# A change to a kernel

A Trainium2 kernel in raw Bass for eight cores. Each change is traced through the code before it is run; then its result is given, and at the end why.

## The inputs

From the reference program:

~~~python
D_MODEL = 2048
BATCH = 4
SEQ = 2048
DEPTH = 1
DA_HEADS = 8
DA_HEAD_DIM = 64
D_ATTN = DA_HEADS * 2 * DA_HEAD_DIM
ROPE_THETA = 500000.0
ROT_DIM = DA_HEAD_DIM // 4
Q_BLOCK = 128
D_CONV = 1024
CONV_WIDTH = 31
NORM_EPS = 1e-6
SUBLN_EPS = 1e-5
LN_EPS = 1e-5
SPLITS = (D_ATTN, D_ATTN, D_ATTN, D_ATTN, 2 * D_CONV, D_CONV, D_MODEL, D_MODEL)
D_IN = D_ATTN * 4 + 2 * D_CONV + D_CONV + 2 * D_MODEL
kernel_name = 'hybrid_diffattn_conformer_gated_merge'
def setup_inputs(seed: int = 0) -> dict:
    key = jax.random.key(seed)
    ks = jax.random.split(key, 20)
    f32 = jnp.float32
    L = DEPTH
    def nrm(k, shape, scale):
        return jax.random.normal(k, shape, f32) * scale
    return {
        'x': jax.random.normal(ks[0], (BATCH, SEQ, D_MODEL), f32),
        'norm_pre_w': 1.0 + nrm(ks[1], (L, D_MODEL), 0.01),
        'w_in': nrm(ks[2], (L, D_MODEL, D_IN), D_MODEL ** -0.5),
        'lambda_q1': nrm(ks[3], (L, DA_HEAD_DIM), 0.1),
        'lambda_k1': nrm(ks[4], (L, DA_HEAD_DIM), 0.1),
        'lambda_q2': nrm(ks[5], (L, DA_HEAD_DIM), 0.1),
        'lambda_k2': nrm(ks[6], (L, DA_HEAD_DIM), 0.1),
        'subln_w': 1.0 + nrm(ks[7], (L, 2 * DA_HEAD_DIM), 0.01),
        'w_o_attn': nrm(ks[8], (L, D_ATTN, D_MODEL), D_ATTN ** -0.5),
        'b_glu': nrm(ks[9], (L, 2 * D_CONV), 0.01),
        'w_dw': nrm(ks[10], (L, CONV_WIDTH, D_CONV), CONV_WIDTH ** -0.5),
        'b_dw': nrm(ks[11], (L, D_CONV), 0.01),
        'ln_g': 1.0 + nrm(ks[12], (L, D_CONV), 0.01),
        'ln_b': nrm(ks[13], (L, D_CONV), 0.01),
        'w_pw2': nrm(ks[14], (L, D_CONV, D_MODEL), D_CONV ** -0.5),
        'b_pw2': nrm(ks[15], (L, D_MODEL), 0.01),
        'w_out': nrm(ks[16], (L, D_MODEL, D_MODEL), D_MODEL ** -0.5),
        'norm_post_w': 1.0 + nrm(ks[17], (L, D_MODEL), 0.01),
    }
~~~

## The kernel

This version passes the check below. Parts that the changes do not touch are left out, as marked.

~~~python
import math
from contextlib import ExitStack
import numpy as np
import ml_dtypes
import concourse.bass as bass
import concourse.mybir as mybir
from concourse.bass_utils import run_bass_kernel_spmd
F32 = mybir.dt.float32
BF16 = mybir.dt.bfloat16
I32 = mybir.dt.int32
AF = mybir.ActivationFunctionType
ALU = mybir.AluOpType
AX = mybir.AxisListType
D = 2048
S = 2048
NB = 4
DIN = 11264
C_Q, C_K, C_V, C_ZA, C_GLU, C_ZC, C_GA, C_GC = 0, 1024, 2048, 3072, 4096, 6144, 7168, 9216
LAM_INIT = 0.8 - 0.6 * math.exp(-0.3 * 0)
ROPE_THETA = 500000.0
CF_BGLU, CF_BDW, CF_LNG, CF_LNB, CF_BPW2, CF_WPRE, CF_SUBLN, CF_N = 0, 16, 24, 32, 40, 56, 72, 200
CW_N = 512
CB_ID, CB_TRI, CB_P32, CB_N = 0, 128, 256, 288
class Trk:
    ENG = ('pe', 'act', 'dve', 'pool', 'sp')
    def __init__(self, nc, es, sem, dsem):
        self.nc = nc
        self.es = es
        self.sem = sem
        self.cnt = {k: 0 for k in self.ENG}
        self.seen = {k: {} for k in self.ENG}
        self.prog = {k: [] for k in self.ENG}
        self.lastw = {}
        self.readers = {}
        self.dsem = dsem
        self.dcnt = {}
        self.pe_dirty = False
    def _wait(self, e, key, val):
        if self.seen[e].get(key, 0) >= val:
            return
        if key == e and val > self.cnt[e]:
            return
        self.seen[e][key] = val
        self.prog[e].append(('wait', key, val))
    def _deps(self, e, reads, writes):
        best = {}
# ... lines 47 to 58 left out
    def _record(self, tok, reads, writes):
        for r in reads:
            lst = self.readers.setdefault(r, [])
            for i, (k, v) in enumerate(lst):
                if k == tok[0]:
                    lst[i] = (k, max(v, tok[1]))
                    break
            else:
                lst.append(tok)
        for w in writes:
            self.lastw[w] = tok
            self.readers[w] = []
    def op(self, e, fn, reads=(), writes=(), sig=True):
        self._deps(e, reads, writes)
        if sig:
            self.cnt[e] += 1
            tok = (e, self.cnt[e])
            if e == 'pe':
                self.pe_dirty = False
        else:
            tok = (e, self.cnt[e] + 1)
            if e == 'pe':
                self.pe_dirty = True
        self.prog[e].append(('op', fn, sig))
        self._record(tok, reads, writes)
        return tok
    def dma(self, e, out, in_, reads=(), writes=(), key=None):
        assert key is not None
        if key not in self.dsem:
            self.dsem[key] = self.es.enter_context(self.nc.semaphore("d%d" % len(self.dsem)))
        self._deps(e, reads, writes)
        self.dcnt[key] = self.dcnt.get(key, 0) + 16
        self.prog[e].append(('dma', (out, in_), key))
        tok = (key, self.dcnt[key])
        self._record(tok, reads, writes)
        return tok
    def handover(self, olds, news):
        best = {}
        for o in olds:
            tk = self.lastw.get(o)
            toks = list(self.readers.get(o, ()))
            if tk is not None:
                toks.append(tk)
            for k, v in toks:
                best[k] = max(best.get(k, 0), v)
        for n in news:
            merged = dict(best)
            for k, v in self.readers.get(n, ()):
                merged[k] = max(merged.get(k, 0), v)
            self.readers[n] = list(merged.items())
    def wait_all_dma(self, e, keys):
        for k in keys:
            self._wait(e, k, self.dcnt[k])
# ... lines 112 to 135 left out
    def run(self, e, eng):
        sem = self.sem[e]
        for it in self.prog[e]:
            if it[0] == 'wait':
                k = it[1]
                eng.wait_ge(self.sem[k] if k in self.sem else self.dsem[k], it[2])
            elif it[0] == 'op':
                ins = it[1](eng)
                if it[2]:
                    ins.then_inc(sem, 1)
            else:
                eng.dma_start(out=it[1][0], in_=it[1][1]).then_inc(self.dsem[it[2]], 16)
def emit(nc, half_d, progs):
    for t in progs:
        t.check()
    def run(e, eng):
        half = eng.value_load(half_d[0:1, 0:1])
        with eng.If(half < 1):
            progs[0].run(e, eng)
        with eng.Else():
            progs[1].run(e, eng)
    with nc.Block() as block:
        @block.tensor
        def _(eng):
            run('pe', eng)
        @block.scalar
        def _(eng):
            run('act', eng)
        @block.vector
        def _(eng):
            run('dve', eng)
        @block.gpsimd
        def _(eng):
            run('pool', eng)
        @block.sync
        def _(eng):
            run('sp', eng)
def panel_cols():
    def rng(c, n=256):
        return list(range(c, c + n))
    def dims(c, j):
        return [c + 64 * hc + 8 * jj + d for jj in (2 * j, 2 * j + 1) for hc in range(16) for d in range(8)]
    p = [rng(C_GLU + 128 * c, 128) + rng(C_GLU + 1024 + 128 * c, 128) for c in range(8)]
    p += [rng(C_ZA + 256 * g) for g in range(4)]
    p += [dims(C_Q, j) for j in range(4)] + [dims(C_K, j) for j in range(4)]
    p += [rng(C_V), rng(C_V + 256), rng(C_ZC), rng(C_V + 512), rng(C_V + 768), rng(C_ZC + 256), rng(C_ZC + 512), rng(C_ZC + 768)]
    for k in range(8):
        p += [rng(C_GA + 256 * k), rng(C_GC + 256 * k)]
    return p
P_GLU, P_ZA, P_Q0, P_Q, P_K0, P_K, P_F = 0, 8, 12, 13, 16, 17, 28
P_V = (20, 21, 23, 24)
P_ZC = (22, 25, 26, 27)
LAST = {0: 2, 1: 2, 2: 3}
ND = 144
# ... lines 190 to 229 left out
def build():
    nc = bass.Bass("TRN2", target_bir_lowering=False)
    def dram(name, shape, dt, kind="ExternalInput"):
        return nc.dram_tensor(name, shape, dt, kind=kind).ap()
    half_d = dram("half", [1, 1], I32)
    io = {"xf": dram("xf", [S * D], F32),
          "xr": dram("xr", [1152, D], F32),
          "wp": dram("wp", [44, 128, 4096], F32),
          "wop": dram("wop", [8, 128, 4096], F32),
# ... lines 239 to 249 left out
    with es:
        ps = es.enter_context(nc.psum_tensor("ps", [128, 4096], F32))[:, :]
        sem = {k: es.enter_context(nc.semaphore("s_" + k)) for k in Trk.ENG}
        dsem = {}
        progs = []
        for half in range(2):
            with ExitStack() as mem:
                t = Trk(nc, es, sem, dsem)
                program(nc, t, Half(half), io, ps, mem)
                progs.append(t)
        emit(nc, half_d, progs)
    return nc
class Bump:
    def __init__(self, base, at=0):
        self.base, self.at = base, at
    def bf(self, n):
        v = self.base[:, self.at // 2:self.at // 2 + n]
        self.at += 2 * n
        return v
    def f32(self, n):
        v = self.base[:, self.at // 2:self.at // 2 + 2 * n].bitcast(F32)
        self.at += 4 * n
        return v
    def skip(self, n):
        self.at += n
        return self
def program(nc, t, H, io, ps, mem):
    NO, NH, NU, NX, HALO, NT, NK = H.no, H.nh, H.nu, H.nx, H.halo, H.nt, H.nk
    XM, FM = max(n for _, n in H.xg), max(n for _, n in H.fg)
    NG = len(H.fg)
    KG = H.kg
    half = H.half
    def sb(name, cols, dt):
        return mem.enter_context(nc.sbuf_tensor("%s%d" % (name, half), [128, cols], dt))[:, :]
    hTo_a = sb("hTo", 16 * NH, BF16)
    hTx_a = sb("hTx", 16 * NX, BF16) if NX else None
    wring = sb("wring", 16384, BF16)
    zoz_a = sb("zoz", NT * 1024, BF16)
    uT_a = sb("uT", 8 * NU, BF16)
    R1 = sb("R1", NH, F32)
    cfs = sb("cfs", CF_N + 2 + 17, F32)
    cbs = sb("cbs", CB_N, BF16)
    small = sb("small", 600, F32)
    r1 = sb("r1", 48640 if half == 0 else 38336, BF16)
    hTo = hTo_a.rearrange("p (a n) -> p a n", a=16)
    hTx = hTx_a.rearrange("p (a n) -> p a n", a=16) if NX else None
    uT = uT_a.rearrange("p (c n) -> p c n", c=8)
    zoz = zoz_a.rearrange("p (i n) -> p i n", i=NT)
    ident = cbs[:, CB_ID:CB_ID + 128]
    tri = cbs[:, CB_TRI:CB_TRI + 128]
    p32 = cbs[:, CB_P32:CB_P32 + 32]
    bglu = cfs[:, CF_BGLU:CF_BGLU + 16]
    bdw = cfs[:, CF_BDW:CF_BDW + 8]
    lng = cfs[:, CF_LNG:CF_LNG + 8]
    lnb = cfs[:, CF_LNB:CF_LNB + 8]
    bpw2 = cfs[:, CF_BPW2:CF_BPW2 + 16]
    wpre = cfs[:, CF_WPRE:CF_WPRE + 16]
    sublnw = cfs[:, CF_SUBLN:CF_SUBLN + 128]
    eps6 = cfs[:, CF_N:CF_N + 1]
    eps5 = cfs[:, CF_N + 1:CF_N + 2]
    neglam = cfs[:, CF_N + 2:CF_N + 3]
    bpw2x = cfs[:, CF_N + 3:CF_N + 19]
    rgrp = small[:, 0:9].rearrange("p (g i) -> p g i", g=3)
    rcol = small[:, 16:32]
    nt_v, nt_i, nt_a, nt_b = (small[:, 64 + 16 * k:80 + 16 * k] for k in range(4))
    lamt = small[:, 128:136]
    ssq2 = small[:, 136:145]
    sq2 = small[:, 145:154]
    rstd2 = small[:, 154:163]
    rsv = small[:, 164:324].rearrange("p (k b c) -> p k b c", k=40, b=2)
    ssqh = small[:, 324:396].rearrange("p (h i) -> p h i", h=8)
    rstdh = small[:, 396:468].rearrange("p (h i) -> p h i", h=8)
    onesf = small[:, 468:596]
    def bank(b, n=512, off=0):
        return ps[:, 512 * b + off:512 * b + off + n]
    def bank_bf(b):
        return ps[:, 512 * b:512 * b + 512].bitcast(BF16)
    m = Bump(r1)
    So = m.f32(NH)
    Sx = m.f32(NX) if NX else None
    So_end = m.at
    u4 = m.bf(4 * NU).rearrange("p (j n) -> p j n", j=4)
    wdg = [m.bf(1024).rearrange("p (k n) -> p k n", k=32) for k in range(2)]
    ysq = m.f32(FM)
    md = Bump(r1)
    dgx = [md.f32(128) for k in range(9)] if NX else []
    mq = Bump(r1, So_end)
    xsq = [mq.f32(4 * XM) for k in range(2)]
    m.at = max(m.at, mq.at)
    z_at = m.at
    ta = [m.f32(XM) for k in range(2)]
    tg_b = [m.f32(XM) for k in range(2)]
    mz = Bump(r1, z_at)
    zat = [mz.f32(512) for k in range(2)]
    assert mz.at <= m.at
    dg = [m.f32(128) for k in range(3)]
    rx_at = m.at
    xso = [m.f32(4 * 160).rearrange("p (a n) -> p a n", a=4) for k in range(4)] if NX else []
    Rx = Bump(r1, rx_at).f32(NX) if NX else None
    xs_at = m.at
    s1 = m.f32(NO)
    s2 = m.f32(NO)
    yT = m.f32(8 * NO).rearrange("p (c n) -> p c n", c=8)
    mx = Bump(r1, xs_at)
    xs = [mx.f32(4 * XM) for k in range(7)]
    assert mx.at <= m.at
    cw = m.f32(CW_N)
    w4v = cw[:, 0:256].rearrange("p (c k) -> p c k", c=8)
    lamv = cw[:, 256:512]
    m = Bump(r1, So_end)
    csb = m.f32(2 * FM)
    crs = m.f32(2 * FM)
    rp = [m.f32(2 * FM) for k in range(2)]
    kst = [m.bf(FM) for k in range(4)]
    m = Bump(r1)
    KT = [m.bf(128 * NK) for k in range(2)]
    QT = [m.bf(NO) for k in range(2)]
    VA = [m.bf(NK * 260).rearrange("p (m h e) -> p m h e", m=NK, h=2) for k in range(2)]
    ET = [m.bf(1024).rearrange("p (c n) -> p c n", c=2) for k in range(3)]
    osb = [m.f32(128 * NT).rearrange("p (i n) -> p i n", i=NT) for k in range(2)]
    accs = [m.f32(520)[:, 0:516].rearrange("p (b c n) -> p b c n", b=2, c=2) for k in range(4)]
    t0s = m.f32(256).rearrange("p (b n) -> p b n", b=2)
# ... lines 372 to 389 left out
    me = Bump(hTo_a)
    xr = [me.f32(D) for k in range(2)]
    ost = [me.f32(D), me.f32(D) if half == 0 else m.f32(D)]
    mu = Bump(uT_a)
    junkG = mu.bf(D)
    wvs = mu.f32(D)
    def load_panel(k, slot):
        dst = wring[:, 4096 * slot:4096 * (slot + 1)]
        for c in range(4):
            t.dma('pool', dst[:, 1024 * c:1024 * (c + 1)], io["wp"][k, :, 1024 * c:1024 * (c + 1)],
                  writes=[('W', slot, c)], key=('Wk', slot, c))
    loaded = set()
    def load_upto(k):
        for n in range(k + 1):
            if n < P_F and n not in loaded:
                loaded.add(n)
                load_panel(n, n % 4)
    def panel(k):
        load_upto(LAST.get(k, k + 3))
        slot = k % 4
        return (wring[:, 4096 * slot:4096 * (slot + 1)].rearrange("p (a n) -> p a n", a=16),
                [('W', slot, c) for c in range(4)])
    t.dma('act', cfs[:, 0:CF_N], io["cf"], writes=['cf'], key='cf')
    t.dma('act', cbs, io["cb"], writes=['cb'], key='cb')
    t.op('dve', lambda e: e.memset(small[:, 0:468], 0.0), writes=['small'])
    t.op('dve', lambda e: e.memset(onesf, 1.0 / 1024), writes=['onesf'])
    t.op('dve', lambda e: e.memset(eps6, 1e-6), writes=['eps6'])
    t.op('dve', lambda e: e.memset(eps5, 1e-5), writes=['eps5'])
    def lam_setup():
        for k in range(2):
            lv = lamv[:, 128 * k:128 * k + 64]
            t.op('dve', lambda e, k=k, lv=lv: e.tensor_tensor(out=lv, in0=lv, in1=lamv[:, 128 * k + 64:128 * k + 128], op=ALU.mult),
                 reads=['cw'], writes=[('lj', k)])
            t.op('dve', lambda e, k=k, lv=lv: e.tensor_reduce(out=lamt[:, k:k + 1], in_=lv, axis=AX.X, op=ALU.add),
                 reads=[('lj', k), 'small'], writes=[('lam', k)])
        t.op('act', lambda e: e.activation(out=lamt[:, 2:4], in_=lamt[:, 0:2], func=AF.Exp), reads=[('lam', 0), ('lam', 1)], writes=['lam2'])
        t.op('dve', lambda e: e.scalar_tensor_tensor(out=neglam, in0=lamt[:, 3:4], scalar=-LAM_INIT, in1=lamt[:, 2:3],
                                                     op0=ALU.add, op1=ALU.subtract), reads=['lam2'], writes=['neglam'])
    def rsqrt_ops(out, src, n, scale, eps, rd, wr):
        v, ti, a, b = nt_v[:, 0:n], nt_i[:, 0:n], nt_a[:, 0:n], nt_b[:, 0:n]
        f = [lambda: t.op('dve', lambda e: e.tensor_scalar(out=v, in0=src, scalar1=scale, scalar2=eps, op0=ALU.mult, op1=ALU.add),
                          reads=rd + ['small'], writes=['nt_v']),
             lambda: t.op('dve', lambda e: e.tensor_scalar(out=ti.bitcast(I32), in0=v.bitcast(I32), scalar1=1, scalar2=None,
                                                           op0=ALU.logical_shift_right), reads=['nt_v', 'small'], writes=['nt_i']),
             lambda: t.op('dve', lambda e: e.tensor_scalar(out=b, in0=v, scalar1=-0.5, scalar2=None, op0=ALU.mult),
                          reads=['nt_v', 'small'], writes=['nt_b']),
             lambda: t.op('dve', lambda e: e.tensor_scalar(out=out.bitcast(I32), in0=ti.bitcast(I32), scalar1=-1.0, scalar2=float(0x5f3759df),
                                                           op0=ALU.mult, op1=ALU.add), reads=['nt_i', 'small'], writes=wr)]
        step = [lambda: t.op('dve', lambda e: e.tensor_tensor(out=a, in0=out, in1=out, op=ALU.mult), reads=wr + ['small'], writes=['nt_a']),
                lambda: t.op('dve', lambda e: e.tensor_tensor(out=a, in0=a, in1=b, op=ALU.mult), reads=['nt_a', 'nt_b'], writes=['nt_a']),
                lambda: t.op('dve', lambda e: e.scalar_tensor_tensor(out=out, in0=a, scalar=1.5, in1=out, op0=ALU.add, op1=ALU.mult),
                             reads=['nt_a'] + wr, writes=wr)]
        return f + 3 * step
    def rsqrt(*a):
        for f in rsqrt_ops(*a):
            f()
    def piece(base, c, n, q, k):
        at = (base + c) * D + 512 * n * q
        return io["xf"][at:at + 512 * n].rearrange("(p a n) -> p a n", p=128, a=4)
    def x_load(idx):
        g, q = divmod(idx, 4)
        c, n = H.xg[g]
        t.dma('sp', xs[idx % 8][:, :, 0:n], piece(0, c, n, q, idx), writes=[('xs', idx % 8)], key=('xs', idx % 8))
    def xt_load(idx):
        g, q = divmod(idx, 4)
        c, n = H.xtg[g]
        t.dma('sp', xso[idx % 4], piece(NH, c, n, q, idx), writes=[('xso', idx % 4)], key=('xso', idx % 4))
    def x_half(xv, nm, q, n, dst, hn):
        if q % 2 == 0:
            t.op('dve', lambda e: e.tensor_tensor(out=dst, in0=xv, in1=wpre[:, 4 * q:4 * q + 4].unsqueeze(2).to_broadcast([128, 4, n]), op=ALU.mult),
                 reads=[nm, 'cf'], writes=[hn])
        else:
            for a in range(4):
                t.op('act', lambda e, a=a: e.activation(out=dst[:, a, :], in_=xv[:, a, :], func=AF.Copy, scale=wpre[:, 4 * q + a:4 * q + a + 1]),
                     reads=[nm, 'cf'], writes=[hn])
    def x_sum(xv, nm, q, sv, sn):
        t.op('dve', lambda e: e.tensor_tensor(out=xv[:, 0:2, :], in0=xv[:, 0:2, :], in1=xv[:, 2:4, :], op=ALU.add), reads=[nm], writes=[nm])
        if q == 0:
            t.op('dve', lambda e: e.tensor_tensor(out=sv, in0=xv[:, 0, :], in1=xv[:, 1, :], op=ALU.add), reads=[nm], writes=[sn])
        else:
            t.op('dve', lambda e: e.tensor_tensor(out=sv, in0=sv, in1=xv[:, 0, :], op=ALU.add), reads=[nm, sn], writes=[sn])
            t.op('dve', lambda e: e.tensor_tensor(out=sv, in0=sv, in1=xv[:, 1, :], op=ALU.add), reads=[nm, sn], writes=[sn])
    def own_half(idx):
        g, q = divmod(idx, 4)
        c, n = H.xg[g]
        x_half(xs[idx % 8][:, :, 0:n], ('xs', idx % 8), q, n, hTo[:, 4 * q:4 * q + 4, c:c + n], ('hTo', g, q))
    def own_sq(idx):
        n = H.xg[idx // 4][1]
        t.op('act', lambda e: e.activation(out=xsq[idx % 2][:, :, 0:n], in_=xs[idx % 8][:, :, 0:n], func=AF.Square),
             reads=[('xs', idx % 8)], writes=[('xsq', idx % 2)])
    def own_sum(idx):
        g, q = divmod(idx, 4)
        c, n = H.xg[g]
        x_sum(xsq[idx % 2][:, :, 0:n], ('xsq', idx % 2), q, So[:, c:c + n], ('So', g))
    def oth_half(idx):
        k, q = divmod(idx, 4)
        c, n = H.xtg[k]
        xv, nm = xso[idx % 4], ('xso', idx % 4)
        x_half(xv, nm, q, n, hTx[:, 4 * q:4 * q + 4, c:c + n], ('hTx', k, q))
        t.op('act', lambda e: e.activation(out=xv, in_=xv, func=AF.Square), reads=[nm], writes=[nm])
    def oth_sum(idx):
        k, q = divmod(idx, 4)
        c, n = H.xtg[k]
        x_sum(xso[idx % 4], ('xso', idx % 4), q, Sx[:, c:c + n], ('Sx', k))
    def halo_copy():
        t.op('dve', lambda e: e.tensor_copy(out=hTx[:, :, NX - 32:NX], in_=hTo[:, :, 0:32]), reads=[('hTo', 0, q) for q in range(4)],
             writes=[('hTx', 7, q) for q in range(4)])
        t.op('dve', lambda e: e.tensor_copy(out=Sx[:, NX - 32:NX], in_=So[:, 0:32]), reads=[('So', 0)], writes=[('Sx', 7)])
    own_res = [('hTo', g, q) for g in range(3) for q in range(4)]
    oth_res = [('hTx', k, q) for k in range(8) for q in range(4)] if NX else []
    own_r = [('R1', g) for g in range(3)]
    def sum_cols(srcs, rd):
        for i, sv in enumerate(srcs):
            t.op('pe', lambda e, i=i, sv=sv: e.matmul(bank(6, 1, i), lhsT=sv, rhs=onesf[:, 0:1], start=True, stop=True),
                 reads=['onesf'] + rd, writes=[('ps', 6)], sig=(i == len(srcs) - 1))
    def tiles_of(g):
        c, n = H.xg[g]
        return [c, c + 128, c + n - 128]
    def own_sums(g):
        sum_cols([So[:, c:c + 128] for c in tiles_of(g)], [('So', g)])
        rsqrt(rgrp[:, g, :], bank(6, 3), 3, 1024.0 / D, 1e-6, [('ps', 6)], [('rgrp', g)])
        for i in range(3):
            t.op('dve', lambda e, i=i: e.tensor_scalar(out=dg[i], in0=ident, scalar1=rgrp[:, g, i:i + 1], scalar2=1024.0, op0=ALU.mult, op1=ALU.mult),
                 reads=['cb', ('rgrp', g)], writes=[('dg', i)])
    def own_factors(g):
        c0, n = H.xg[g]
        for i, c in enumerate(tiles_of(g)):
            t.op('pe', lambda e, i=i, c=c: e.matmul(bank(7, 128, c - c0), lhsT=onesf, rhs=dg[i], start=True, stop=True),
                 reads=['onesf', ('dg', i)], writes=[('ps', 7)])
        t.op('act', lambda e: e.activation(out=R1[:, c0:c0 + n], in_=bank(7, n), func=AF.Copy), reads=[('ps', 7)], writes=[('R1', g)])
    def own_cols():
        sum_cols([So[:, HALO + 128 * i:HALO + 128 * i + 128] for i in range(NT)], [('So', g) for g in range(3)])
        rsqrt(rcol[:, NX // 128:NK], bank(6, NT), NT, 1024.0 / D, 1e-6, [('ps', 6)], ['rcolo'])
    def oth_sums():
        sum_cols([Sx[:, 128 * i:128 * i + 128] for i in range(9)], [('Sx', k) for k in range(8)])
        rsqrt(rcol[:, 0:9], bank(6, 9), 9, 1024.0 / D, 1e-6, [('ps', 6)], ['rcolx'])
    def oth_factors():
        for i in range(9):
            t.op('dve', lambda e, i=i: e.tensor_scalar(out=dgx[i], in0=ident, scalar1=rcol[:, i:i + 1], scalar2=1024.0, op0=ALU.mult, op1=ALU.mult),
                 reads=['cb', 'rcolx'], writes=[('dgx', i)])
    def oth_spread():
        for g in range(3):
            b = 7 - g
            for i in range(3):
                t.op('pe', lambda e, i=i, g=g, b=b: e.matmul(bank(b, 128, 128 * i), lhsT=onesf, rhs=dgx[3 * g + i], start=True, stop=True),
                     reads=['onesf', ('dgx', 3 * g + i)], writes=[('ps', b)], sig=(i == 2))
            t.op('act', lambda e, g=g, b=b: e.activation(out=Rx[:, 384 * g:384 * g + 384], in_=bank(b, 384), func=AF.Copy),
                 reads=[('ps', b)], writes=[('Rx', g)])
    gpar = {}
    def glu_mm(cc, g):
        w, rw = panel(P_GLU + cc)
        c, n = H.xg[g]
        par = len(gpar) % 2
        gpar[cc, g] = par
        for x in (1, 0):
            for dc in range(16):
                t.op('pe', lambda e, dc=dc, x=x: e.matmul(
                    bank(2 * par + x, n), lhsT=w[:, dc, 128 * x:128 * x + 128], rhs=hTo[:, dc, c:c + n],
                    start=(dc == 0), stop=(dc == 15)), reads=[rw[dc // 4], ('hTo', g, dc // 4)], writes=[('ps', 2 * par + x)], sig=(dc == 15))
    def glu_ev(cc, g):
        par = gpar[cc, g]
# ... lines 551 to 565 left out
    def shift_load(cc):
        v = io["usc"][cc].rearrange("(j c) n -> c j n", j=4)
        for i in range(4):
            tok = t.dma('sp', u4[32 * i:32 * i + 32, :, 0:NU - 3], v[:, :, i:i + NU - 3], reads=[('usc', cc)], writes=[('u4', i)], key='u4')
        for i in range(4):
            t.lastw[('u4', i)] = tok
    def wd_build(cc):
        t.op('dve', lambda e: e.tensor_tensor(
            out=wdg[cc % 2], in0=p32.unsqueeze(1).to_broadcast([128, 32, 32]),
            in1=w4v[:, cc, :].unsqueeze(2).to_broadcast([128, 32, 32]), op=ALU.mult),
            reads=['cb', 'cw'], writes=[('wdg', cc % 2)])
    ccnt = [0]
    def conv(cc):
        rd = [('wdg', cc % 2)] + [('u4', i) for i in range(4)]
# ... lines 580 to 611 left out
        def banks(b):
            return ps[:, 512 * b:512 * (b + NG)].rearrange("p (g n) -> p g n", g=NG)[:, :, 0:FM]
        def grp(v):
            return v.rearrange("p (g n) -> p g n", g=NG)
# ... lines 616 to 620 left out
    def stats_end():
        t.op('dve', lambda e: e.reciprocal(out=s2, in_=s2), reads=all_s2, writes=all_s2)
    def ln_epi(cc):
        yn = [('yT', cc, g) for g in range(NG)]
        t.op('dve', lambda e: e.tensor_tensor(out=yT[:, cc, :], in0=yT[:, cc, :], in1=s1, op=ALU.subtract), reads=yn + all_s1, writes=yn)
        t.op('dve', lambda e: e.tensor_tensor(out=yT[:, cc, :], in0=yT[:, cc, :], in1=s2, op=ALU.mult), reads=yn + all_s2, writes=yn)
        t.op('act', lambda e: e.activation(out=uT[:, cc, 32:NU], in_=yT[:, cc, :], func=AF.Silu, scale=lng[:, cc:cc + 1], bias=lnb[:, cc:cc + 1]),
             reads=yn + ['cf'], writes=[('uT', cc, g) for g in range(3)] + [('u2T', cc, g) for g in range(NG)])
    class Banks:
        def __init__(self, ids):
            self.ids, self.n = ids, 0
        def take(self):
            self.n += 1
            return self.ids[(self.n - 1) % len(self.ids)]
    def tok_tile(kt):
        if kt < NX // 128:
            return (lambda dc: hTx[:, dc, 128 * kt:128 * kt + 128]), oth_res
        c = HALO + 128 * kt - NX
        return (lambda dc: hTo[:, dc, c:c + 128]), own_res
    def proj_chunks(pk, tiles, box, banks, evac):
        def pc(c):
            if c == 0:
                box['b'] = banks.take()
                box['w'], box['rw'] = panel(pk)
            b, w = box['b'], box['w']
            x = c // 2
            get, rd = tok_tile(tiles[x])
            for dc in range(8 * (c % 2), 8 * (c % 2) + 8):
                t.op('pe', lambda e, dc=dc: e.matmul(bank(b, 256, 256 * x), lhsT=get(dc), rhs=w[:, dc, :], start=(dc == 0), stop=(dc == 15)),
                     reads=[box['rw'][dc // 4]] + rd, writes=[('ps', b)], sig=(dc == 15 and x == len(tiles) - 1))
            if c == 2 * len(tiles) - 1:
                evac(b)
        return [lambda c=c: pc(c) for c in range(2 * len(tiles))]
    def units(n0, n1):
        return [list(range(k, min(k + 2, n1))) for k in range(n0, n1, 2)]
# ... lines 656 to 676 left out
    def moving(g):
        c, n, t0, own = KG[g]
        if own:
            return (lambda dc: hTo[:, dc, c:c + n]), own_res, R1[:, c:c + n], own_r
        return (lambda dc: hTx[:, dc, c:c + n]), oth_res, Rx[:, c:c + n], [('Rx', c // 384)]
    def chunk_mm(pk, ci, g, b):
        w, rw = panel(pk)
        get, rd, _, _ = moving(g)
        n = KG[g][1]
        for dc in range(16):
            t.op('pe', lambda e, dc=dc: e.matmul(bank(b, n), lhsT=w[:, dc, 128 * ci:128 * ci + 128], rhs=get(dc), start=(dc == 0), stop=(dc == 15)),
                 reads=[rw[dc // 4]] + rd, writes=[('ps', b)], sig=(dc == 15))
    def chunk_out(isq, j, g, fill):
        k = kcnt[0] % 4
        kcnt[0] += 1
        c, n, t0, own = KG[g]
        at = t0 - H.first if isq else t0
        fill(kst[k][:, 0:n], ('kst', k))
        t.dma('sp', (qsw if isq else ksw)[j][:, :, at:at + n], kst[k][:, 0:n], reads=[('kst', k)],
              writes=[('qs' if isq else 'ks', j, g)], key=('kst', k))
    def kq_plain(pk, isq, jp, ci, g, banks):
        b = banks.take()
        chunk_mm(pk, ci, g, b)
        _, _, rv, rn = moving(g)
        n = KG[g][1]
        chunk_out(isq, 2 * jp + ci, g, lambda o, nm: t.op(
            'dve', lambda e: e.tensor_tensor(out=o, in0=bank(b, n), in1=rv, op=ALU.mult), reads=[('ps', b)] + rn, writes=[nm]))
    def pair2(v, n):
        return v[:, 0:2 * n].rearrange("p (a n) -> p a n", a=2)
    def cs_load(g):
        n = KG[g][1]
        t.dma('sp', csb[:, 0:2 * n], io["cst"][g, :, 0:2 * n], writes=['csb'], key='csb')
    def cs_scale(g):
        n = KG[g][1]
        _, _, rv, rn = moving(g)
        t.op('dve', lambda e: e.tensor_tensor(out=pair2(crs, n), in0=pair2(csb, n), in1=rv.unsqueeze(1).to_broadcast([128, 2, n]), op=ALU.mult),
             reads=['csb'] + rn, writes=['crs'])
# ... lines 714 to 722 left out
        rd = [('rp', 0), ('rp', 1)]
# ... lines 724 to 727 left out
    def load_head(h):
        t.dma('sp', KT[h % 2], io["ks"][h, :, 0:128 * NK], reads=[('ks', j, g) for j in range(8) for g in range(len(KG))], writes=[('KT', h % 2)], key=('KT', h % 2))
        t.dma('sp', QT[h % 2], io["qs"][h, :, 0:NO], reads=[('qs', j, g) for j in range(8) for g in range(NG)], writes=[('QT', h % 2)], key=('QT', h % 2))
# ... lines 731 to 733 left out
        def evac(b):
            vcnt[0] += 1
            for x, kt in enumerate(tiles):
                sv = bank(b, 256, 256 * x).rearrange("p (h e) -> p h e", h=2)
                dv = VA[slot][:, kt, :, 0:128]
                rc = rcol[:, kt:kt + 1]
                if half == 0 or vcnt[0] % 2:
                    t.op('act', lambda e, sv=sv, dv=dv, rc=rc: e.activation(out=dv, in_=sv, func=AF.Copy, scale=rc),
                         reads=[('ps', b), 'rcolo', 'rcolx'], writes=[('VA', slot, kt)])
                else:
                    t.op('dve', lambda e, sv=sv, dv=dv, rc=rc: e.tensor_scalar(out=dv, in0=sv, scalar1=rc, scalar2=None, op0=ALU.mult),
                         reads=[('ps', b), 'rcolo', 'rcolx'], writes=[('VA', slot, kt)])
        return proj_chunks(P_V[g], tiles, {}, banks, evac)
    pairs = [(h,) + st for h in range(8) for st in H.steps()]
    NS = len(H.slots)
# ... lines 749 to 753 left out
        rd = [('KT', hp), ('QT', hp)]
# ... lines 755 to 761 left out
        src = ps[:, 512 * pb:512 * pb + 1024].rearrange("p (c n) -> p c n", c=2)[:, :, 0:w]
# ... lines 763 to 787 left out
    def run_late(n):
        for _ in range(min(n, len(late))):
            late.pop(0)[1]()
# ... lines 791 to 797 left out
        src = ps[:, 2048:2048 + 512 * nq].rearrange("p (b c n) -> p b c n", b=nq, c=2)[:, :, :, 0:129]
# ... lines 799 to 820 left out
            def scaled(i):
                v = zoz[:, i, 128 * h:128 * h + 128]
                t.op('dve', lambda e: e.scalar_tensor_tensor(out=v, in0=ob[:, i, :], scalar=rstdh[:, h, i:i + 1], in1=v,
                                                             op0=ALU.mult, op1=ALU.mult),
                     reads=[('osb', h % 2, i), ('rstdh', h), ('oz', i, h)], writes=[('oz', i, h)])
                if i == NT - 1:
                    oz_done.add(h)
# ... lines 828 to 882 left out
    def wait_for(e, names):
        t._deps(e, names, [])
    def own_run(i):
        own_half(i)
        own_sq(i)
        if i % 4:
            own_sum(i - 1)
        if i % 4 == 3:
            own_sum(i)
# ... lines 892 to 894 left out
    load_upto(0)
    wait_for('sp', [('W', 0, 1)])
    for i in range(4, 8):
        x_load(i)
    wait_for('pool', [('xs', 5)])
    load_upto(2)
    for i in range(4):
        own_run(i)
    wait_for('sp', [('W', 2, 1)])
    for i in range(4):
        x_load(8 + i)
# ... lines 906 to 916 left out
    if NX:
        wait_for('sp', [('xs', 2)])
        for i in range(4):
            xt_load(i)
# ... lines 921 to 951 left out
    NP = 4 * len(H.xtg)
    def oth_run():
        if nx[0] > 0:
            oth_sum(nx[0] - 1)
            if nx[0] + 3 < NP:
                xt_load(nx[0] + 3)
        if nx[0] < NP:
            oth_half(nx[0])
        nx[0] += 1
    glu_ev(2, 2)
    nc_ = [0]
    def next_conv():
        c = nc_[0]
        nc_[0] += 1
        conv(c)
        if c + 1 < 8:
            shift_load(c + 1)
            wd_build(c + 1)
# ... lines 970 to 980 left out
    t.handover([('xs', 7)], [('oz', i, h) for i in range(NT) for h in range(8)])
    t.handover([('ta', 0), ('ta', 1), ('tg', 0), ('tg', 1)], [('zat', 0), ('zat', 1)])
    zb = Banks([0, 1, 2, 3])
    own_units = units(NX // 128, NK)
# ... lines 985 to 995 left out
    kqbuf = ['csb', 'crs', ('rp', 0), ('rp', 1)] + [('kst', k) for k in range(4)]
    t.handover(phase1, kqbuf)
    cs_load(0)
    stats()
    kb = Banks(list(range(8)))
    epi = [0]
    def next_epi():
        if epi[0] < 8:
            ln_epi(epi[0])
            epi[0] += 1
# ... lines 1006 to 1018 left out
    if NX:
        assert nx[0] == NP + 1
        oth_sums()
        t.handover([('So', k) for k in range(3)] + [('Sx', k) for k in range(8)], [('dgx', k) for k in range(9)])
        t.handover([('xso', k) for k in range(4)], [('Rx', k) for k in range(3)])
        oth_factors()
    for g in range(len(KG)):
# ... lines 1026 to 1037 left out
    attbuf = [('KT', 0), ('KT', 1), ('QT', 0), ('QT', 1), ('Vone', 0), ('Vone', 1)] + [('VA', k, u) for k in range(2) for u in range(NK)] \
        + [('ET', k) for k in range(3)] + [('osb', p, i) for p in range(2) for i in range(NT)] + [('accs', k) for k in range(4)] \
        + ['t0s', ('zt', 0), ('zt', 1), 'zs']
    t.handover(phase0 + phase1 + lnbuf + kqbuf + [('Rx', k) for k in range(3)], attbuf)
    load_head(0)
    load_head(1)
# ... lines 1044 to 1052 left out
    for g in range(4):
# ... lines 1054 to 1061 left out
        else:
            t.handover(oth_res + lnbuf + ['cw', ('lj', 0), ('lj', 1)], ozT_all + [('wop', 0)] + ([('wop', 1)] if NX else []))
        if g != 1:
            turns = [f for h in range(6) for f in oz_turns(h, fb)]
# ... lines 1066 to 1086 left out
    def f_load(n):
        load_panel(P_F + n, n % 4)
    def wop_load(pi):
        t.dma('pool', wopb[pi % 2].rearrange("p w a n -> p (w a n)"), io["wop"][pi], writes=[('wop', pi % 2)], key=('wop', pi % 2))
    def woutA_load(q4):
        t.dma('pool', woutA[:, 4 * q4:4 * q4 + 4, :].rearrange("p a n -> p (a n)"), io["wout"][q4], writes=[('woutA', q4)], key=('woutA', q4))
    def woutB_load(q4):
        t.dma('pool', wring[:, 4096 * q4:4096 * (q4 + 1)], io["wout"][4 + q4],
              writes=[('W', q4, c) for c in range(4)], key=('woutB', q4))
    f_load(0)
    f_load(1)
    wop_load(0)
    f_load(2)
    f_load(3)
    t.handover(attbuf, [('mT', n, g) for n in range(16) for g in range(NG)] + [('woutA', q) for q in range(4)] + [('ost', 1, 0), ('ost', 1, 1)])
    def f_begin():
        tb = Banks([6, 7, 4, 5])
        for h in (6, 7):
            for f in oz_turns(h, tb):
                f()
        t.handover([('oz', i, h) for i in range(NT) for h in range(8)], ['sga', 'sgc', 'f1', 'f2'] + ([] if NX else [('wop', 1)]))
        wop_load(1)
    it = 0
    for pi in range(8):
# ... lines 1111 to 1114 left out
        for ci in range(2):
            nch = pi * 2 + ci
            cs = slice(128 * ci, 128 * ci + 128)
            for tg, (c0, n) in enumerate(H.fg):
                b0 = 4 * (it % 2)
                it += 1
                o = [bank(b0 + k, n) for k in range(4)]
                for k, w, slot in ((0, wga, sa), (1, wgc, sc)):
                    for dc in range(16):
                        t.op('pe', lambda e, dc=dc, k=k, w=w, o=o, cs=cs, c0=c0, n=n: e.matmul(
                            o[k], lhsT=w[:, dc, cs], rhs=hTo[:, dc, HALO + c0:HALO + c0 + n], start=(dc == 0), stop=(dc == 15)),
                            reads=[('W', slot, dc // 4)] + own_res, writes=[('ps', b0 + k)], sig=(dc == 15))
                for fc in range(8):
                    t.op('pe', lambda e, fc=fc, o=o, wsl=wsl, cs=cs, c0=c0, n=n: e.matmul(
                        o[3], lhsT=wsl[:, 1, fc, cs], rhs=uT[:, fc, 32 + c0:32 + c0 + n], start=(fc == 0), stop=(fc == 7)),
                        reads=[('wop', pi % 2)] + [('u2T', c, tg) for c in range(8)], writes=[('ps', b0 + 3)], sig=(fc == 7))
                if it == 1:
                    f_begin()
                for fc in range(8):
                    t.op('pe', lambda e, fc=fc, o=o, wsl=wsl, cs=cs, c0=c0, n=n: e.matmul(
                        o[2], lhsT=wsl[:, 0, fc, cs], rhs=ozT[:, fc, c0:c0 + n], start=(fc == 0), stop=(fc == 7)),
                        reads=[('wop', pi % 2)] + ozT_all, writes=[('ps', b0 + 2)], sig=(fc == 7))
                Rg = R1[:, HALO + c0:HALO + c0 + n]
                for k, sg, nm in ((0, sga[:, 0:n], 'sga'), (1, sgc[:, 0:n], 'sgc')):
                    t.op('dve', lambda e, k=k, sg=sg, o=o, Rg=Rg: e.tensor_tensor(out=sg, in0=o[k], in1=Rg, op=ALU.mult),
                         reads=[('ps', b0 + k)] + own_r, writes=[nm])
                    t.op('act', lambda e, sg=sg: e.activation(out=sg, in_=sg, func=AF.Sigmoid), reads=[nm], writes=[nm])
                f1v, f2v, sgav, sgcv = (v[:, 0:n] for v in (f1, f2, sga, sgc))
                t.op('dve', lambda e, o=o, f1v=f1v, sgav=sgav: e.tensor_tensor(out=f1v, in0=o[2], in1=sgav, op=ALU.mult),
                     reads=[('ps', b0 + 2), 'sga'], writes=['f1'])
                t.op('dve', lambda e, o=o, f2v=f2v, sgcv=sgcv, nch=nch: e.scalar_tensor_tensor(out=f2v, in0=o[3], scalar=bpw2x[:, nch:nch + 1], in1=sgcv,
                                                                                             op0=ALU.add, op1=ALU.mult),
                     reads=[('ps', b0 + 3), 'sgc', 'bpw2x'], writes=['f2'])
                t.op('dve', lambda e, nch=nch, c0=c0, n=n, f1v=f1v, f2v=f2v: e.scalar_tensor_tensor(
                    out=mT[:, nch, c0:c0 + n], in0=f2v, scalar=0.5, in1=f1v, op0=ALU.mult, op1=ALU.add),
                    reads=['f1', 'f2'], writes=[('mT', nch, tg)])
        for n in (2 * pi + 4, 2 * pi + 5):
            if n < 16:
                f_load(n)
        if pi + 2 < 8:
            wop_load(pi + 2)
        if 2 <= pi < 6:
            woutA_load(pi - 2)
        if pi == 6:
            woutB_load(0)
            woutB_load(1)
    woutB_load(2)
    woutB_load(3)
    woutB = wring.rearrange("p (a n) -> p a n", a=16)
    t.handover(own_res, [('xr', 0), ('xr', 1)] + [('ost', p, hh) for p in range(2 if half == 0 else 1) for hh in range(2)])
    t.handover([('u2T', c, g) for c in range(8) for g in range(NG)] + [('uT', c, g) for c in range(8) for g in range(3)], ['junkG', 'wvs'])
    def g_mm(i, npn):
        b = 4 * (i % 2) + npn
        c0 = (npn % 2) * 512
        mres = [('mT', tg) for tg, (c, n) in enumerate(H.fg) if c < 128 * i + 128 and c + n > 128 * i]
        for dc in range(16):
            wsrc = woutA if npn < 2 else woutB
            wres = [('woutA', dc // 4)] if npn < 2 else [('W', dc // 4, c) for c in range(4)]
            t.op('pe', lambda e, dc=dc, wsrc=wsrc: e.matmul(
                bank(b), lhsT=mT[:, dc, i * 128:(i + 1) * 128], rhs=wsrc[:, dc, c0:c0 + 512], start=(dc == 0), stop=(dc == 15)),
                reads=wres + [('mT', dc, tg) for _, tg in mres], writes=[('ps', b)], sig=(dc == 15))
    def g_load(i):
        t.dma('sp', xr[i % 2], io["xr"][128 * i:128 * i + 128, :], writes=[('xr', i % 2)], key=('xr', i % 2))
    def g_out(i):
        par = i % 2
        b0 = 4 * par
        pall = ps[:, 512 * b0:512 * b0 + 2048]
        pres = [('ps', b0 + k) for k in range(4)]
        t.op('act', lambda e: e.activation(out=junkG, in_=pall, func=AF.Square, accum_out=ssq2[:, i:i + 1]),
             reads=pres + ['small'], writes=['junkG', ('ssq2', i)])
        t.op('act', lambda e: e.activation(out=sq2[:, i:i + 1], in_=ssq2[:, i:i + 1], func=AF.Sqrt, scale=1.0 / D, bias=eps6),
             reads=[('ssq2', i), 'eps6'], writes=[('sq2', i)])
        t.op('dve', lambda e: e.reciprocal(out=rstd2[:, i:i + 1], in_=sq2[:, i:i + 1]), reads=[('sq2', i)], writes=[('rstd2', i)])
        for hh in range(2):
            c0 = 1024 * hh
            ph = [('ps', b0 + 2 * hh), ('ps', b0 + 2 * hh + 1)]
            ov = ost[par][:, c0:c0 + 1024]
            t.op('dve', lambda e, c0=c0, ov=ov: e.scalar_tensor_tensor(
                out=ov, in0=pall[:, c0:c0 + 1024], scalar=rstd2[:, i:i + 1], in1=wvs[:, c0:c0 + 1024],
                op0=ALU.mult, op1=ALU.mult), reads=ph + [('rstd2', i), 'wvs'], writes=[('ost', par, hh)])
            t.op('dve', lambda e, c0=c0, ov=ov: e.tensor_tensor(out=ov, in0=ov, in1=xr[par][:, c0:c0 + 1024], op=ALU.add),
                 reads=[('xr', par), ('ost', par, hh)], writes=[('ost', par, hh)])
            t.dma('sp', io["out"][i * 128:(i + 1) * 128, c0:c0 + 1024], ov, reads=[('ost', par, hh)], key=('out', par, hh))
    t.dma('sp', wvs, io["wvec"], writes=['wvs'], key='wvs')
    g_load(0)
    g_load(1)
    for i, npn in ((0, 0), (0, 1), (1, 0), (1, 1), (0, 2), (0, 3)):
        g_mm(i, npn)
    g_out(0)
    g_mm(1, 2)
    g_mm(1, 3)
    g_load(2)
    g_out(1)
    for i in range(2, NT):
        for npn in range(4):
            g_mm(i, npn)
        if i + 1 < NT:
            g_load(i + 1)
        g_out(i)
    t.wait_all_dma('sp', [('out', p, hh) for p in range(2) for hh in range(2)])
def host_consts(inputs, H):
    cf = np.zeros((128, CF_N), np.float32)
    inv = (ROPE_THETA ** (-np.arange(0, 16, 2, dtype=np.float64) / 16)).astype(np.float32)
    cst = np.zeros((5, 128, 896), np.float32)
    for g, (c, n, t0, own) in enumerate(H.kg):
        pos = np.arange(t0, t0 + n).astype(np.float32)
        ang = (pos[:, None] * inv[None, :]).astype(np.float32).astype(np.float64)
        cs = np.stack([np.cos(ang), np.sin(ang)]).astype(np.float32)
        cst[g, :, 0:2 * n] = np.tile(cs.transpose(2, 0, 1), (16, 1, 1)).reshape(128, 2 * n)
    cf[:, CF_BGLU:CF_BGLU + 16] = inputs['b_glu'][0].reshape(16, 128).T
    cf[:, CF_BDW:CF_BDW + 8] = inputs['b_dw'][0].reshape(8, 128).T
    cf[:, CF_LNG:CF_LNG + 8] = inputs['ln_g'][0].reshape(8, 128).T
    cf[:, CF_LNB:CF_LNB + 8] = inputs['ln_b'][0].reshape(8, 128).T
    cf[:, CF_BPW2:CF_BPW2 + 16] = inputs['b_pw2'][0].reshape(16, 128).T
    cf[:, CF_WPRE:CF_WPRE + 16] = inputs['norm_pre_w'][0].reshape(16, 128).T
    cf[:, CF_SUBLN:CF_SUBLN + 128] = inputs['subln_w'][0][None, :]
    cw = np.zeros((128, CW_N), np.float32)
    wpad = np.zeros((32, 1024), np.float32)
    wpad[1:] = inputs['w_dw'][0]
    cw[:, 0:256] = wpad.reshape(8, 4, 8, 4, 32).transpose(1, 4, 2, 3, 0).reshape(128, 256)
    lam = np.concatenate([inputs['lambda_q1'][0], inputs['lambda_k1'][0], inputs['lambda_q2'][0], inputs['lambda_k2'][0]])
    cw[:, 256:512] = lam[None, :]
    cb = np.zeros((128, CB_N), np.float32)
    cb[:, CB_ID:CB_ID + 128] = np.eye(128)
    cb[:, CB_TRI:CB_TRI + 128] = np.arange(128)[:, None] <= np.arange(128)[None, :]
    cb[:, CB_P32:CB_P32 + 32] = np.tile(np.eye(32), (4, 1))
    return cf, cw, cb.astype(ml_dtypes.bfloat16), cst
def feature_major(x, groups):
    out = []
    for c, n in groups:
        v = x[c:c + n].reshape(n, 4, 4, 128).transpose(1, 3, 2, 0)
        out.append(np.ascontiguousarray(v).reshape(-1))
    return np.concatenate(out)
def make_in_maps(inputs):
    x = np.asarray(inputs['x'], np.float32)
    w3 = np.asarray(inputs['w_in'], np.float32)[0].reshape(16, 128, DIN)
    wp = np.empty((44, 128, 4096), np.float32)
    for k, cols in enumerate(panel_cols()):
        wp[k] = w3[:, :, cols].transpose(1, 0, 2).reshape(128, 4096)
    w_o = np.asarray(inputs['w_o_attn'], np.float32)[0].reshape(8, 128, 8, 256)
    w_p = np.asarray(inputs['w_pw2'], np.float32)[0].reshape(8, 128, 8, 256)
    wop = np.ascontiguousarray(np.stack([w_o, w_p]).transpose(3, 2, 0, 1, 4)).reshape(8, 128, 4096)
    wo = np.asarray(inputs['w_out'], np.float32)[0].reshape(4, 4, 128, 2, 1024)
    wout = np.ascontiguousarray(wo.transpose(3, 0, 2, 1, 4)).reshape(8, 128, 4096)
    wvec = np.empty((128, D), np.float32)
# ... lines 1260 to 1262 left out
    for core in range(8):
        b = core // 2
        H = Half(core % 2)
# ... lines 1266 to 1269 left out
        if H.nx:
            oth = feature_major(x[b], H.xtg)
            xf[own.size:own.size + oth.size] = oth
        xr = np.zeros((1152, D), np.float32)
        xr[0:H.no] = x[b, H.first:H.first + H.no]
        cf, cw, cb, cst = host_consts(npin, H)
        maps.append({"half": np.full((1, 1), H.half, np.int32), "xf": xf, "xr": xr, "wp": wp, "wop": wop, "wout": wout,
                     "cf": cf, "cw": cw, "cb": cb, "cst": cst, "wvec": wvec})
    return maps
def kernel(**inputs):
    nc = build()
    maps = make_in_maps(inputs)
    res = run_bass_kernel_spmd(nc, maps, core_ids=list(range(8)))
    out = np.empty((NB, S, D), np.float32)
    for core in range(8):
        H = Half(core % 2)
        out[core // 2, H.first:H.first + H.no] = np.asarray(res.results[core]["out"], np.float32)[0:H.no]
    return out
~~~

## The check

Each version is built for the chip and then run in the instruction-level simulator with its race detector on. The run must end, and the outputs must be finite and agree with the reference within bounds. A version can fail by a data race, a semaphore race, a deadlock, NaN or inf, wrong values, a read of memory that it has not written, or a refusal by the build. The simulator fills memory that was never written with NaN and refuses most reads of bytes that still belong to an earlier tile.

## Change 1, to the kernel above

~~~diff
--- before.py
+++ after.py
@@ -320,6 +320,7 @@
     ssqh = small[:, 324:396].rearrange("p (h i) -> p h i", h=8)
     rstdh = small[:, 396:468].rearrange("p (h i) -> p h i", h=8)
     onesf = small[:, 468:596]
+    ssq4 = small[:, 596:600]
     def bank(b, n=512, off=0):
         return ps[:, 512 * b + off:512 * b + off + n]
     def bank_bf(b):
@@ -1175,6 +1176,14 @@
                 reads=wres + [('mT', dc, tg) for _, tg in mres], writes=[('ps', b)], sig=(dc == 15))
     def g_load(i):
         t.dma('sp', xr[i % 2], io["xr"][128 * i:128 * i + 128, :], writes=[('xr', i % 2)], key=('xr', i % 2))
+    def g_square(i, b, k, n=1):
+        src = ps[:, 512 * b:512 * (b + n)]
+        t.op('act', lambda e: e.activation(out=junkG[:, 0:512 * n], in_=src, func=AF.Square, accum_out=ssq4[:, k:k + 1]),
+             reads=[('ps', b + x) for x in range(n)] + ['small'], writes=['junkG', ('ssq4', k)])
+    def g_root(i, rd):
+        t.op('act', lambda e: e.activation(out=sq2[:, i:i + 1], in_=ssq2[:, i:i + 1], func=AF.Sqrt, scale=1.0 / D, bias=eps6),
+             reads=[('ssq2', i), 'eps6'], writes=[('sq2', i)])
+        t.op('dve', lambda e: e.reciprocal(out=rstd2[:, i:i + 1], in_=sq2[:, i:i + 1]), reads=[('sq2', i)], writes=[('rstd2', i)])
     def g_out(i):
         par = i % 2
         b0 = 4 * par
@@ -1182,9 +1191,7 @@
         pres = [('ps', b0 + k) for k in range(4)]
         t.op('act', lambda e: e.activation(out=junkG, in_=pall, func=AF.Square, accum_out=ssq2[:, i:i + 1]),
              reads=pres + ['small'], writes=['junkG', ('ssq2', i)])
-        t.op('act', lambda e: e.activation(out=sq2[:, i:i + 1], in_=ssq2[:, i:i + 1], func=AF.Sqrt, scale=1.0 / D, bias=eps6),
-             reads=[('ssq2', i), 'eps6'], writes=[('sq2', i)])
-        t.op('dve', lambda e: e.reciprocal(out=rstd2[:, i:i + 1], in_=sq2[:, i:i + 1]), reads=[('sq2', i)], writes=[('rstd2', i)])
+        g_root(i, pres)
         for hh in range(2):
             c0 = 1024 * hh
             ph = [('ps', b0 + 2 * hh), ('ps', b0 + 2 * hh + 1)]
@@ -1195,6 +1202,26 @@
             t.op('dve', lambda e, c0=c0, ov=ov: e.tensor_tensor(out=ov, in0=ov, in1=xr[par][:, c0:c0 + 1024], op=ALU.add),
                  reads=[('xr', par), ('ost', par, hh)], writes=[('ost', par, hh)])
             t.dma('sp', io["out"][i * 128:(i + 1) * 128, c0:c0 + 1024], ov, reads=[('ost', par, hh)], key=('out', par, hh))
+    def g_last(i):
+        par = i % 2
+        b0 = 4 * par
+        t.handover([('ost', par, hh) for hh in range(2)], [('ol', k) for k in range(4)])
+        def ov(k):
+            return ost[par][:, 512 * k:512 * k + 512]
+        for k in range(4):
+            g_mm(i, k)
+            g_square(i, b0 + k, k)
+            if k == 3:
+                t.op('dve', lambda e: e.tensor_reduce(out=ssq2[:, i:i + 1], in_=ssq4, axis=AX.X, op=ALU.add),
+                     reads=[('ssq4', x) for x in range(4)] + ['small'], writes=[('ssq2', i)])
+            t.op('dve', lambda e, k=k: e.tensor_tensor(out=ov(k), in0=bank(b0 + k), in1=wvs[:, 512 * k:512 * k + 512], op=ALU.mult),
+                 reads=[('ps', b0 + k), 'wvs', ('ssq4', k)], writes=[('ol', k)])
+        g_root(i, [])
+        for k in range(4):
+            t.op('dve', lambda e, k=k: e.scalar_tensor_tensor(
+                out=ov(k), in0=ov(k), scalar=rstd2[:, i:i + 1], in1=xr[par][:, 512 * k:512 * k + 512], op0=ALU.mult, op1=ALU.add),
+                reads=[('xr', par), ('ol', k), ('rstd2', i)], writes=[('ol', k)])
+            t.dma(('sp', 'act')[k % 2], io["out"][i * 128:(i + 1) * 128, 512 * k:512 * k + 512], ov(k), reads=[('ol', k)], key=('outl', k))
     t.dma('sp', wvs, io["wvec"], writes=['wvs'], key='wvs')
     g_load(0)
     g_load(1)
@@ -1205,13 +1232,13 @@
     g_mm(1, 3)
     g_load(2)
     g_out(1)
-    for i in range(2, NT):
+    for i in range(2, NT - 1):
         for npn in range(4):
             g_mm(i, npn)
-        if i + 1 < NT:
-            g_load(i + 1)
+        g_load(i + 1)
         g_out(i)
-    t.wait_all_dma('sp', [('out', p, hh) for p in range(2) for hh in range(2)])
+    g_last(NT - 1)
+    t.wait_all_dma('sp', [('out', p, hh) for p in range(2) for hh in range(2)] + [('outl', k) for k in range(4)])
 def host_consts(inputs, H):
     cf = np.zeros((128, CF_N), np.float32)
     inv = (ROPE_THETA ** (-np.arange(0, 16, 2, dtype=np.float64) / 16)).astype(np.float32)
~~~

### Trace

1. Hunks in order.
- New `ssq4 = small[:, 596:600]`, four fp32 columns of `small`.
- New `g_square` (ACT Square of one PSUM bank into `junkG[:, 0:512]`, accumulator into `ssq4[:, k]`, names `junkG`, `('ssq4', k)`) and `g_root` (Sqrt, reciprocal).
- `g_out` calls `g_root(i, pres)` in place of the two inline ops.
- New `g_last`: handover `ost` to `('ol', k)`, banks `b0..b0+3`, reduce into `ssq2[:, i]`, 512-column slices of `ost[par]`, four output DMAs on keys `('outl', k)` from SP and ACT.
- The loop runs to `NT - 2`, `g_load(i + 1)` is unconditional, `g_last(NT - 1)` follows, and the final wait adds four keys.

2. Bounds of `ssq4`. `small = sb("small", 600, F32)` and `onesf = small[:, 468:596]`, so 596:600 lies inside the tensor and overlaps no other view. SBUF does not grow.

3. Who writes `ssq4` before the first read? `memset(small[:, 0:468], 0.0)` stops at 468, so 596:600 holds NaN until `g_square`. The reduce reads `('ssq4', 0..3)` and is emitted at k == 3, after four `g_square` calls that write columns 0, 1, 2, 3. Does `accum_out` read its destination? The Trainium skill, "ScalarE activation tables: per-element evaluation and per-set limits", states that the accumulator output sums the fp32 results along the free dimension into the engine's accumulator, not into the destination's old content. On that statement each column is written rather than added to. Against it stands one hint: `ssq2` at 136:145 lies inside the zeroed range and the accumulating op lists `'small'` as a read. That memset also covers other statistics, so it does not show that zero is needed. Whether the simulator treats the destination as an input is not fixed by a printed line; this stays a residual risk.

4. `g_root` in `g_out`. The two ops carry the same operands and names as the removed lines; `rd` is unused. No wait is lost.

5. Loop by hand. `ssq2` has 9 columns and `xr` 1152 rows, so NT is at most 9; `Half` is left out. For NT = 9: i = 2 loads tile 3 into `xr[1]` and runs `g_out(2)` on banks 0-3; i = 5 loads tile 6 into `xr[0]`, banks 4-7; i = 7 loads tile 8 into `xr[0]`, banks 4-7; `g_last(8)` has par 0, b0 0. The old condition `i + 1 < NT` held for every i up to NT - 2, so the loads are the same set. For NT = 7, `g_last(6)` also has par 0; an odd last index would give par 1 and banks 4-7, with `g_mm` using `4 * (i % 2) + npn`, equal to `b0 + k`.

6. Reuse of `ost[par]`. `g_out(i - 2)` left DMAs on `('out', par, hh)` reading `('ost', par, hh)`. `handover` collects the last writer and the readers of both halves into `readers[('ol', k)]` for all four k. The first multiply writes `('ol', k)`, a write against recorded readers. `_deps` is partly left out; the printed `handover` stores exactly the DVE and DMA tokens it needs. `g_out(i - 1)` uses the other parity, and the handover is emitted after both, so the tokens are complete.

7. PSUM banks. `g_mm(i, k)` writes `('ps', b0 + k)`, last read by the ACT Square and the DVE ops of `g_out(i - 2)` under `pres` and `ph`, the same names. The group starts with `start=(dc == 0)` and signals at dc == 15, so both readers depend on the completing matmul. Can ACT and DVE read one bank together? The Trainium skill, "PSUM — Partial Sum Buffer", warns that a read against a read from two engines collides. The multiply lists `('ssq4', k)` among its reads, written by the Square of that bank, so DVE starts on bank b0 + k only after ACT has finished it. While DVE reads bank b0, ACT squares b0 + 1 and PE writes b0 + 1 or later: different banks, and ACT waits for PE on its own bank. Bank 6 and 7 readers from `g_out(i - 1)` are on the other parity.

8. ACT neighbours. Four Squares write `junkG[:, 0:512]` in turn, after the full-width Square of `g_out(i - 1)`, all under `'junkG'`. `_wait` drops a same-engine wait only when `val > self.cnt[e]`; `op` calls `_deps` before raising the count, so a signalled earlier op is waited for. Output shape 128 x 512 bf16 matches the 512 fp32 source columns.

9. DVE chain. At k == 3 the reduce reads four ACT results and writes `('ssq2', i)`; Sqrt reads that name; the reciprocal reads `('sq2', i)`; each final op reads `('rstd2', i)`, `('ol', k)` and `('xr', par)`. The k = 0 final op directly follows the reciprocal and uses `rstd2` as a pointer scalar. The Trainium skill, "VectorE: DVE Perf Modes", warns that this is stale without a semaphore; the reciprocal is signalled and its token value equals the count, so `_wait` keeps it. `xr[par]` was loaded by `g_load(i)` in the last loop trip. `wvs` is loaded before the first `g_out`.

10. Operand legality. The multiply has one PSUM input and one SBUF input, 128 x 512 fp32. The final op has two SBUF inputs and a pointer scalar, all from partition 0. The reduce takes 128 x 4 to 128 x 1. The DMAs are fp32 SBUF to fp32 DRAM with no cast, and ACT issues DMAs already for `cf`.

11. Values. The old form is (p · rstd) · w + x; the new form is (p · w) · rstd + x in fp32. The four partial sums cover 4 x 512 = 2048 columns, scaled by 1/D. Columns 0:512, 512:1024, 1024:1536, 1536:2048 of `wvs`, `xr` and `out` match bank k, since `g_mm` uses `woutA` for npn 0, 1 and `woutB` for 2, 3 as before. Only rounding differs.

12. Semaphores. Each `('outl', k)` has its own semaphore, one DMA, count 16. The semaphores are shared by the two halves, of which a core runs one branch, and `dcnt` is per program. SP waits for all four, including k = 1 and 3 issued from ACT. The `('out', p, hh)` keys all exist from `g_out(0)` and `g_out(1)`, and the wait uses the reduced `dcnt`. Four more semaphores is small against the 256 on the core, of which some are reserved; the total cannot be formed. Every wait refers to an op emitted earlier; the ACT DMAs wait for DVE ops that need only the earlier Sqrt, so no cycle forms.

13. Weighing. No certain fault was found. The riskiest shared access is the DVE read of bank b0 + k beside the ACT Square, closed by `('ssq4', k)` in `reads=[('ps', b0 + k), 'wvs', ('ssq4', k)]`. The overwrite of `ost[par]` is closed by the handover. The open risk is the unzeroed `ssq4`, which would give NaN or a refused read only if `accum_out` added to its destination. The version is expected to pass.

Verdict before the run: it passes the check (chance of passing: 80 in 100).

### Result

The version passed the check. It also gave the right result on a Trainium2 chip.

## Why change 1 passed

A near version failed with a data race:

~~~text
PsumBankConflict: PSUM bank conflict (core 0): DVE READ(ps) and the earlier Activation READ(ps) both use PSUM bank 0, partitions 0-31, and nothing orders them: the earlier instruction is Activation instruction #485 and engine DVE is only synchronized with Activation instructions through #484.
Prior Instruction I-19837 : ACT Activation out=[dt.bfloat16@uT0_set:[[9472, 128], [1, 512]], dt.float32@small0_set+596:[[600, 128], [1, 1]]] in=[dt.float32@ps_set:[[4096, 128], [1, 512]], 0, 1, 0] func=ActivationFunctionType.Square  update:S[s_act]++1
[cut]
~~~

From that version to this one:

~~~diff
--- before.py
+++ after.py
@@ -1216,5 +1216,5 @@
                      reads=[('ssq4', x) for x in range(4)] + ['small'], writes=[('ssq2', i)])
             t.op('dve', lambda e, k=k: e.tensor_tensor(out=ov(k), in0=bank(b0 + k), in1=wvs[:, 512 * k:512 * k + 512], op=ALU.mult),
-                 reads=[('ps', b0 + k), 'wvs'], writes=[('ol', k)])
+                 reads=[('ps', b0 + k), 'wvs', ('ssq4', k)], writes=[('ol', k)])
         g_root(i, [])
         for k in range(4):
~~~

The most fragile place is `g_last`, where each PSUM bank now has two readers close together: the ACT Square in `g_square` and the DVE multiply `in0=bank(b0 + k)`. Both list `('ps', b0 + k)` only as a read, which orders each after the matmul group but not against the other. The deciding rule comes from the Trainium skill, "PSUM — Partial Sum Buffer": two engines on one bank and quadrant at once raise a collision error, read against read included, and the readers mostly get wrong data.

The line that keeps it right is `reads=[('ps', b0 + k), 'wvs', ('ssq4', k)]`. The Square of bank b0 + k writes `('ssq4', k)`, so DVE waits until it has completed.

The near version lacks that name. Its message agrees with the skill page: the prior instruction I-19837 is a Square of bank 0 with its accumulator at `small0_set+596`, which is `ssq4[:, 0:1]`, so k = 0 and b0 = 0. DVE was synchronized through #484, one short of #485. The DVE instruction is cut from the message; it is likely the k = 0 multiply.

In `g_out` the same pairing is protected by `('rstd2', i)`, which descends from the Square through Sqrt and the reciprocal. In `g_last` the multiply precedes `g_root`, so that protection is gone and `('ssq4', k)` replaces it.

The trace in hindsight. Step 7 decided it: it raised the ACT-read against DVE-read collision and closed it with `('ssq4', k)`, the very name the near version lacks.

No step's conclusion is found false, but the word "only" in step 8 is too strong: `_wait` also returns early on `if self.seen[e].get(key, 0) >= val`, which skips a wait that the engine has already made and so loses no ordering.

The result settles step 3's doubt: `ssq4` at 596:600, outside the memset of 0:468, gave no NaN and no refused read in the simulator, and the chip run was right. It also settles the unformed semaphore total in step 12, since the build accepted four more.

Step 5 rested on an assumed NT, `Half` being left out; bank 0 in the message confirms par 0 for core 0. Steps 6, 8 and 9 rested partly on the left-out body of `_deps`.

To carry over. When a change moves a DVE read of a PSUM bank ahead of the statistic that used to chain it behind an ACT read of the same bank, check that something still orders the DVE read after the ACT op, such as a name written by the ACT op, or one that descends from it, among the DVE op's reads. A shared read of the bank name alone left the two engines unordered here.
